# A change to a kernel

A Trainium2 kernel in raw Bass. Each change is traced through the code before it is run; then its result is given, and at the end why.

## The inputs

From the reference program:

~~~python
D_MODEL = 1024
BATCH = 1
SEQ = 1024
DEPTH = 2
N_MIXERS = 2
N_A_LAYERS = (DEPTH + 1) // 2
N_B_LAYERS = DEPTH // 2
A_HEADS = 16
A_HEAD_DIM = 64
A_WIDTH = A_HEADS * A_HEAD_DIM
DILATION_PAIRS = ((128, 1), (512, 4), (2048, 16))
N_DIL = len(DILATION_PAIRS)
A_QBLOCK = 128
A_IN_COLS = N_DIL * 3 * A_WIDTH + A_WIDTH
SSM_INNER = 2 * D_MODEL
SSM_HEAD_DIM = 64
SSM_HEADS = SSM_INNER // SSM_HEAD_DIM
SSM_STATE = 128
SSM_GROUPS = 4
SSM_CONV = 5
SSM_CHUNK = 128
SSM_CONV_DIM = SSM_INNER + 2 * SSM_GROUPS * SSM_STATE
SSM_IN_COLS = SSM_INNER + SSM_CONV_DIM + 2 * SSM_HEADS
DEEPNORM_ALPHA = (2 * DEPTH) ** 0.25
DEEPNORM_BETA = (8 * DEPTH) ** -0.25
LN_EPS = 1e-5
RMS_EPS = 1e-5
kernel_name = "hybrid_dilated_attn_ssd_encoder"
_drawn_inputs = setup_inputs
def setup_inputs(seed: int = 0) -> dict:
    key = jax.random.key(seed)
    ks = jax.random.split(key, 20)
    f32 = jnp.float32
    nrm = lambda k, shape, scale: jax.random.normal(k, shape, f32) * scale
    x = jax.random.normal(ks[0], (BATCH, SEQ, D_MODEL), f32)
    c = jax.random.normal(ks[1], (BATCH, D_MODEL), f32)
    ada_w = nrm(ks[2], (DEPTH, D_MODEL, 3 * D_MODEL), D_MODEL ** -0.5)
    ada_b = nrm(ks[3], (DEPTH, 3 * D_MODEL), 0.02)
    ln_g = 1.0 + nrm(ks[4], (DEPTH, D_MODEL), 0.02)
    ln_b = nrm(ks[5], (DEPTH, D_MODEL), 0.02)
    a_w_in = nrm(ks[6], (N_A_LAYERS, D_MODEL, A_IN_COLS), D_MODEL ** -0.5)
    a_w_out = nrm(ks[7], (N_A_LAYERS, A_WIDTH, D_MODEL), DEEPNORM_BETA * A_WIDTH ** -0.5)
    b_w_in = nrm(ks[8], (N_B_LAYERS, D_MODEL, SSM_IN_COLS), D_MODEL ** -0.5)
    b_conv_w = nrm(ks[9], (N_B_LAYERS, SSM_CONV, SSM_CONV_DIM), SSM_CONV ** -0.5)
    b_conv_b = nrm(ks[10], (N_B_LAYERS, SSM_CONV_DIM), 0.02)
    dt0 = jnp.exp(jax.random.uniform(ks[11], (N_B_LAYERS, 2, SSM_HEADS), f32,
                                     math.log(1e-3), math.log(1e-1)))
    b_dt_bias = dt0 + jnp.log(-jnp.expm1(-dt0))
    b_a_log = jnp.log(jax.random.uniform(ks[12], (N_B_LAYERS, 2, SSM_HEADS), f32, 1.0, 16.0))
    b_d = 1.0 + nrm(ks[13], (N_B_LAYERS, SSM_HEADS), 0.02)
    b_norm_w = 1.0 + nrm(ks[14], (N_B_LAYERS, SSM_INNER), 0.02)
    b_w_out = nrm(ks[15], (N_B_LAYERS, SSM_INNER, D_MODEL), DEEPNORM_BETA * SSM_INNER ** -0.5)
    return {"x": x, "c": c, "ada_w": ada_w, "ada_b": ada_b, "ln_g": ln_g, "ln_b": ln_b,
            "a_w_in": a_w_in, "a_w_out": a_w_out,
            "b_w_in": b_w_in, "b_conv_w": b_conv_w, "b_conv_b": b_conv_b,
            "b_dt_bias": b_dt_bias, "b_a_log": b_a_log, "b_d": b_d,
            "b_norm_w": b_norm_w, "b_w_out": b_w_out}
def setup_inputs(seed=0):
    import zlib
    import numpy as np
    out = dict(_drawn_inputs(seed))
    spreads = {}
    factors = {'ada_b': 4.64, 'b_conv_b': 8.0, 'b_d': 8.0, 'b_norm_w': 8.0}
    for name, (base, spread) in spreads.items():
        noise = np.random.default_rng([zlib.crc32(name.encode()), seed]).standard_normal(out[name].shape)
        drawn = base * np.exp(spread * noise) if base else spread * noise
        out[name] = __import__('jax').numpy.asarray(drawn.astype(out[name].dtype))
    for name, factor in factors.items():
        out[name] = (out[name] * factor).astype(out[name].dtype)
    return out
~~~

## The kernel

This version passes the check below. Parts that the changes do not touch are left out, as marked.

~~~python
from contextlib import ExitStack
import concourse.bass as bass
from concourse import mybir
F32 = mybir.dt.float32
F32R = mybir.dt.float32r
ALU = mybir.AluOpType
ACT = mybir.ActivationFunctionType
P = 128
SEQ = 1024
D = 1024
KT = D // P
HALF = 512
DEPTH = 2
# ... lines 14 to 17 left out
PAIRS = HEADS // 2
DILS = (1, 4, 16)
RADIUS = 64
MASKED = -2.0 ** 100
KC0 = SEQ + 2 * RADIUS
VT2, Q2, K2, VT0, Q0, K0, GATE, VT1, Q1, K1 = range(10)
FIRST_TILES = (VT0, Q0, K0, VT1, Q1, K1)
# ... lines 25 to 32 left out
        g, which = TILE_GROUP[kind]
# ... lines 34 to 72 left out
class Chain:
    def __init__(self, eng, sem, base):
        self.eng, self.sem, self.base, self.n = eng, sem, base, 0
    def link(self, ins):
        self.n += 1
        ins.then_inc(self.sem, 1)
        self.eng.wait_ge(self.sem, self.base + self.n)
def bcast(ap, n):
    return ap.unsqueeze(len(ap.shape)).broadcast_to(list(ap.shape) + [n])
def attention_phase(nc, io, keep):
    with ExitStack() as ctx:
        def sb(name, shape, dt=F32):
            return ctx.enter_context(nc.sbuf_tensor(name, shape, dt))
        def ps(name, shape):
            return ctx.enter_context(nc.psum_tensor(name, shape, F32))
        def sem(name):
            return nc.alloc_semaphore(name)
        ident = keep["ident"]
        nw = sb("num_wide", [P, 6, SEQ])
        num, wide = nw[:, 0:3], nw[:, 3:6]
        w_raw = sb("w_raw", [P, 2, KT, P])
        w_hi, w_lo = sb("w_hi", [P, 2, KT, P], F32R), sb("w_lo", [P, 2, KT, P], F32R)
        with nc.sbuf_tensor("y_last", [P, 2, SEQ], F32R) as y_last:
            pass
        qk2 = sb("qk2", [P, 2, SEQ])
        with nc.sbuf_tensor("a_slot", [P, 2 * SEQ], F32) as a_slot:
            pass
# ... lines 100 to 107 stand in the diff
        slope = sb("slope", [P, 2])
        qscale = sb("qscale", [P, 2])
        prob = sb("prob", [P, 2, HALF])
# ... lines 111 to 116 left out
        bcol = sb("ada_b_cols", [P, 2, 3 * KT])
        ones = sb("ones", [P, 1])
        trunk = keep["trunk"]
# ... lines 120 to 125 stand in the diff
        EIGHTH = 3 * D // 8
        n_rows = nw[:, 3:6].rearrange("p a c -> p (a c)").rearrange("p (k c) -> p k c", k=KT)
        n_acc = n_rows[:, 0, :]
        NE = EIGHTH // P
        pp = ps("pp", [P, 2, HALF])
# ... lines 131 to 141 stand in the diff
        acc = [pp, sp_, tp, op]
        MT = SEQ // P
        W_OUT0 = 10 * PAIRS
# ... lines 145 to 154 left out
        c_in, c_exp, b_in, ones_set = sem("c_in"), sem("c_exp"), sem("b_in"), sem("ones_set")
        a_in, a_used = [sem(f"a_in{i}") for i in range(AR)], sem("a_used")
        g_in, g_used = [sem("g_in0"), sem("g_in1")], sem("g_used")
        n_in, n_used = [sem("n_in0"), sem("n_in1")], sem("n_used")
        x_in = [sem(f"xT_in{i}") for i in range(KT // 2)]
        brow_in = sem("brow_in")
        col_full, mods_ready = sem("col_full"), sem("mods_ready")
        h_made, h_hi, h_lo = [sem("h_made0"), sem("h_made1")], sem("h_hi"), sem("h_lo")
        gate_full, gate_copied, gate_out = sem("gate_full"), sem("gate_copied"), sem("gate_out")
        ncol_full, n_set = sem("ncol_full"), sem("n_set")
        m_step = sem("m_step")
        const_in = sem("const_in")
        w_in = [sem("w_in0"), sem("w_in1")]
        hi_done, lo_done = sem("hi_done"), sem("lo_done")
        pp_full, pp_free = sem("pp_full"), sem("pp_free")
        s_full, s_free = sem("s_full"), sem("s_free")
        tops_begun, p_ready = sem("tops_begun"), sem("p_ready")
        t_full, t_free = sem("t_full"), sem("t_free")
# ... lines 173 to 202 left out
        def programs(block, after):
            @block.sync
            def _(sp):
                def load(n, slot):
                    sp.dma_start(w_raw[:, slot], io["a_w"][n]).then_inc(w_in[slot], 16)
                def stats_out(g):
                    for s in range(2):
                        for h in range(2):
                            r0, p0 = 32 * s + 8 * h + 16 * g, slice(16 * h, 16 * h + 16)
# ... lines 212 to 231 left out
                def weights_out(j):
# ... lines 233 to 237 left out
                    rows = io["merge_rows"].rearrange("g (h t) -> h g t", h=2)
                    for h in range(2):
                        sp.dma_start(wide[HD * h:HD * h + HD], rows[h].partition_broadcast(HD)
# ... lines 241 to 247 stand in the diff
                                 ).then_inc(g_in[k % 2], 16)
                def load_next(e):
                    for half in range(2):
                        src = io["ada_w"][1, HALF * half:HALF * half + HALF, bass.ds(EIGHTH * e, EIGHTH)]
                        sp.dma_start(n_rows[:, 4 * half:4 * half + 4, :],
                                     src.rearrange("(k p) c -> p k c", p=P)).then_inc(n_in[half], 16)
                def load_first(n):
# ... lines 255 to 288 stand in the diff
                sp.wait_ge(gate_copied, 1)
                sp.dma_start(io["gate_row"][0:1, :], g_row).then_inc(gate_out, 16)
                with sp.Fori(0, PAIRS - 1) as j:
                    for f in range(4, 14):
# ... lines 293 to 297 left out
                        sp.wait_ge(lo_done, 10 * j + (6 + f - 1))
                        load(10 * j + (6 + f), f % 2)
                    weights_out(j)
                def load_w_out(k):
                    n = W_OUT0 + k
                    sp.wait_ge(lo_done, n - 1)
# ... lines 304 to 328 left out
                after["load"](sp, 0)
                after["load_constants"](sp)
                for m in range(MT):
# ... lines 332 to 334 left out
                    sp.dma_start(io["x1"][m], x1[:, m]).then_inc(out_sent, 16)
                    if m == 1:
                        after["load"](sp, 1)
# ... lines 338 to 347 stand in the diff
                        pool.wait_ge(wide_in, 32 * j + 32)
                    pool.wait_ge(o_free, 10 * j + 2 + (4, 8, 10)[g])
                    nc.gpsimd.tensor_tensor(wide[:, g, :], wide[:, g, :], num[:, g, :],
                                            ALU.mult).then_inc(num_used, 1)
                def merge(j):
# ... lines 353 to 360 left out
                    y = keep["trunk"][:].rearrange("p (m k i r) -> p k r m i", k=PAIRS, m=SEQ // P, r=16)
                    y = y[:, j] if isinstance(j, int) else y[:, bass.ds(j, 1)].rearrange(
                        "p a r m i -> p (a r) m i")
                    a, b = (t.rearrange("p (r m i) -> p r m i", r=16, m=SEQ // P)
# ... lines 365 to 380 left out
                for k in range(KT):
                    n = W_OUT0 + k
                    pool.wait_ge(hi_done, n + 1)
                    nc.gpsimd.tensor_tensor(wo_lo[:, k, :], w_raw[:, n % 2].rearrange("p k c -> p (k c)"),
                                            wo_hi[:, k, :].bitcast(F32), ALU.subtract).then_inc(lo_done, 1)
# ... lines 386 to 393 left out
            @block.tensor
            def _(pe):
# ... lines 396 to 402 stand in the diff
                                pp[:, par, :], w[:, slot, k, :],
                                keep[h][:, k, half * HALF:(half + 1) * HALF],
                                start=(k == 0 and n == 0), stop=(k == KT - 1 and n == 2))
                    if part == 3:
                        last.then_inc(pp_full, 1)
                def scores(j, d):
                    g, n0, nt = duo_of(d)
                    if d == 0:
                        pe.wait_ge(pp_free, 20 * j + 8)
                    if d == 4:
                        pe.wait_ge(pp_free, 20 * j + 14)
                    if d == 8:
                        pe.wait_ge(pp_free, 20 * j + 20)
                    pe.wait_ge(s_free, UNITS * j + (2 * d + 2))
                    for t in range(nt):
                        n = n0 + t
                        k0, (c, w) = first_key(g, n), score_columns(g, t)
                        for h in range(2):
                            rows = slice(HD * h, HD * h + HD)
                            last = nc.tensor.matmul(sp_[:, h, c:c + w],
                                                    qT[g][rows, P * n:P * n + P],
                                                    kT[g][rows, k0:k0 + w], start=True, stop=True)
                            if t == nt - 1:
                                last.then_inc(s_full, 1)
                def transpose_probs(j, u, at, par):
                    pe.wait_ge(p_ready, UNITS * j + (u + 1))
                    pe.wait_ge(t_free, T0 + at + 1)
# ... lines 430 to 432 left out
                    last.then_inc(t_full, 1)
                def transpose_v(at, par, half, units_done):
                    pe.wait_ge(pp_free, units_done)
                    pe.wait_ge(t_free, at + 1)
                    for c in range(4):
                        c0 = half * HALF + c * P
                        last = nc.tensor.transpose(tp[:, par, c * P:(c + 1) * P],
                                                   vT[:, c0:c0 + P], ident[:])
                    last.then_inc(t_full, 1)
# ... lines 442 to 446 left out
                def transpose_stats(at, par):
                    pe.wait_ge(t_free, at + 1)
                    nc.tensor.transpose(tp[:, par, 0:P], mz[:], ident[:]).then_inc(t_full, 2)
                def transpose_stats_and_sum(j, at, par):
                    pe.wait_ge(t_free, at + 1)
                    nc.tensor.transpose(tp[:, par, 0:P], mz[:], ident[:])
                    pe.wait_ge(n_used, KT * j + 2 * KT)
                    next_sums(par).then_inc(t_full, 2)
                def transpose_early_stats(at, par):
                    pe.wait_ge(t_free, at + 1)
                    nc.tensor.transpose(tp[0:64, par, 0:P], mz[:, 0:64], ident[:]).then_inc(t_full, 2)
                def out_products(m, ks):
                    last = None
                    for k in ks:
                        if m == 0:
                            pe.wait_ge(lo_done, W_OUT0 + k + 1)
                        if k < PAIRS - 1:
                            hi, lo = y_hi[:, m % 2, k, :], y_lo[:, m % 2, k, :]
                        else:
                            hi, lo = (y_last[:, i, m * P:(m + 1) * P] for i in range(2))
# ... lines 467 to 473 left out
                def values(j, d, at):
                    g, n0, nt = duo_of(d)
                    pe.wait_ge(t_free, T0 + at + 3)
# ... lines 477 to 486 left out
                    for t in range(nt):
                        n = n0 + t
                        keys = (n, (n + 1) % 8) if g == 0 else (n,)
                        for i, kt in enumerate(keys):
# ... lines 491 to 498 left out
                def gate_products():
                    for half in range(2):
                        last = nc.tensor.matmul(op[0:1, half, :], ones[:], g_acc[:, half * HALF:(half + 1) * HALF],
# ... lines 502 to 525 stand in the diff
                        next_sums(0).then_inc(ncol_full, 1)
                        scores(0, 0)
                    for part in range(4):
                        project(un, un % 2, un // 2, un // 2 % 2, un % 2, part)
# ... lines 530 to 539 stand in the diff
                        for part in parts:
                            project(20 * j + 12 + u, u % 2, 10 * j + (6 + u // 2), u // 2 % 2, u % 2, part)
                def new_v(j, d, table):
# ... lines 543 to 571 left out
                def last_pair(j):
                    for d in range(DUOS):
# ... lines 574 to 583 left out
                        if d in FIRST_TILE_AT:
                            if d == 5:
                                pe.wait_ge(pp_free, 20 * PAIRS + 2)
# ... lines 587 to 597 left out
                for m in range(1, 4):
                    if m == 1:
                        pe.wait_ge(s_free, UNITS * PAIRS + 2)
                    elif m == 2:
# ... lines 602 to 618 left out
                    after["transpose_x"](pe, k, 0)
                    out_products(MT - 1, (k,)).then_inc(part_done if k < PAIRS - 1 else chunk_done, 1)
            @block.scalar
# ... lines 622 to 637 stand in the diff
                            act.wait_ge(y_done, j + 1)
                        else:
                            act.wait_ge(gate_done, 2 * j + 1)
                        by_r = src.rearrange("p (i r) -> p r i", r=16)
                        nc.scalar.activation(th[:].rearrange("p (r i) -> p r i", r=16), by_r, ACT.Tanh,
                                             scale=0.5)
                        dst = gate[:].rearrange("p (r i) -> p r i", r=16)[:, :, 32 * half:32 * half + 32]
                        put(dst, by_r, scale=0.5).then_inc(pp_free, 1)
                        return
                    g, which = TILE_GROUP[kind]
                    buf = (qT[g], kT[g], vT)[which]
                    kw = {"scale": qscale[:, scale_col:scale_col + 1]} if which == 0 else {}
                    if g == 0 and which > 0:
                        if half == 0:
                            if which == 1:
                                put(buf[:, SEQ + RADIUS:KC0], src[:, 0:RADIUS])
                            ins = put(buf[:, RADIUS:RADIUS + HALF], src)
                        elif which == 1:
                            put(buf[:, 0:RADIUS], src[:, HALF - RADIUS:HALF])
                            ins = put(buf[:, RADIUS + HALF:RADIUS + SEQ], src)
                        else:
                            put(buf[:, 0:RADIUS], src[:, HALF - RADIUS:HALF])
                            ins = put(buf[:, RADIUS + HALF:SEQ], src[:, 0:HALF - RADIUS])
                    elif g == 0:
                        dst = buf[:].rearrange("p (n r i) -> p n i r", n=8, r=16)
                        ins = put(dst[:, 4 * half:4 * half + 4],
                                  src.rearrange("p (n i r) -> p n i r", n=4, r=16), **kw)
                    elif g == 1 and which == 0:
                        dst = buf[:].rearrange("p (r b a i) -> p b i a r", r=4, b=2, a=4)
                        ins = put(dst[:, half], src.rearrange("p (i a r) -> p i a r", a=4, r=4), **kw)
                    else:
                        d = DILS[g]
                        dst = buf[:, 0:SEQ].rearrange("p (r i) -> p i r", r=d)
                        ins = put(dst[:, t0 // d:(t0 + HALF) // d, :],
                                  src.rearrange("p (i r) -> p i r", r=d), **kw)
                    ins.then_inc(pp_free, 1)
# ... lines 674 to 683 left out
                def numerators(j, d):
# ... lines 685 to 691 left out
                    elif g == 1:
# ... lines 693 to 702 left out
                act.sem_inc(pp_free, 2)
# ... lines 704 to 706 left out
                split_hi(0, 0, 1)
                def modulated(dst, k):
                    return nc.scalar.activation(dst, trunk[:, k * D:(k + 1) * D], ACT.Identity,
                                                bias=mods[:, 0, k:k + 1], scale=mods[:, 0, KT + k:KT + k + 1])
                for k in range(KT):
                    if k % 2 == 0:
# ... lines 713 to 732 stand in the diff
                evacuate(0, 11, 1, K1, 1, 0)
                def weights_at(j, f):
                    split_hi(10 * j + (6 + f), f % 2, 5 * j + (3 + f // 2 + 1))
                def unit(j, n, kinds, table):
                    k = kinds[n // 2]
                    if k in (VT2, VT0, VT1) and n % 2 == 0:
                        before = {VT2: None, VT0: ("v", 2, 1), VT1: ("v", 0, 1)}[k]
                        act.wait_ge(t_full, T0 + NT * j + (table[before] + 1 if before else 0))
                    evacuate(j, 20 * j + 12 + n, n % 2, k, n % 2, 0 if k == Q2 else 1)
                def first_duo(j, before):
# ... lines 743 to 749 left out
                    unit(j, 0, STEP_TILES, T_AT)
                STEP_TILES = tuple(range(10))
                first_duo(0, False)
                with act.Fori(0, PAIRS - 1) as j:
                    for d in range(1, DUOS):
                        unit(j, 2 * d - 1, STEP_TILES, T_AT)
# ... lines 756 to 769 left out
                def split_w_out(k):
                    n = W_OUT0 + k
                    act.wait_ge(w_in[n % 2], 16 * (n // 2 + 1))
                    if k == 0:
                        act.wait_ge(pp_full, 20 * PAIRS)
                    put(wo_hi[:, k, :], w_raw[:, n % 2].rearrange("p k c -> p (k c)")).then_inc(hi_done, 1)
                def split_y(m):
                    if m < 2:
                        act.wait_ge(y_done, PAIRS)
                        act.wait_ge(pp_full, 20 * PAIRS - 2 + 2 * m)
# ... lines 780 to 836 left out
            def _(dve):
# ... lines 838 to 852 left out
                def copy_t(ev, at, par, last_pair=False):
                    dve.wait_ge(t_full, at + 1)
# ... lines 855 to 870 left out
                def silu(j, unit, half):
                    dve.wait_ge(pp_free, 20 * j + 12 + unit + 3)
# ... lines 873 to 887 left out
                cm_ = Chain(dve, m_step, 0)
# ... lines 889 to 893 left out
                def weigh_rows(k, acc, src, used):
                    if k == 0:
                        ins = nc.vector.tensor_scalar(acc, src, cond[:, k:k + 1], None, ALU.mult)
                    else:
                        dve.wait_ge(used, k)
                        ins = nc.vector.scalar_tensor_tensor(acc, src, cond[:, k:k + 1], acc, ALU.mult, ALU.add)
                    ins.then_inc(used, 1)
                def weigh_next(e, ks):
                    for k in ks:
                        if k % 4 == 0:
                            dve.wait_ge(n_in[k // 4], 16 * e + 16)
                        if k == 0:
                            ins = nc.vector.tensor_scalar(n_acc, n_acc, cond[:, 0:1], None, ALU.mult)
                        else:
                            dve.wait_ge(n_used, KT * e + k)
                            ins = nc.vector.scalar_tensor_tensor(n_acc, n_rows[:, k, :], cond[:, k:k + 1], n_acc,
                                                                 ALU.mult, ALU.add)
                        ins.then_inc(n_used, 1)
                def columns_next(e, par):
                    return nc.vector.tensor_copy(mods[:, 1, bass.ds(NE * e, NE)], tp[:, par, P:P + NE])
                def gate_row():
                    dve.wait_ge(gate_full, 1)
# ... lines 916 to 950 stand in the diff
                    dve.wait_ge(g_in[k % 2], 16 * (k // 2 + 1))
                    weigh_rows(k, g_acc, g_ring[k % 2], g_used)
                for at in range(2):
                    copy_t(("v", at // 2, at % 2), at, at % 2)
                weigh_next(0, range(KT))
                gate_row()
                for at in range(2, T0):
                    copy_t(("v", at // 2, at % 2), at, at % 2)
# ... lines 959 to 961 left out
                ch0.link(nc.vector.tensor_scalar(slope[:], slope[:], -1.0, None, ALU.mult))
# ... lines 963 to 1005 left out
                dve.wait_ge(b_in, 48)
# ... lines 1007 to 1046 left out
                def normalise(m):
# ... lines 1048 to 1050 left out
                    for n in range(2):
                        ins = nc.vector.tensor_tensor(t[:, n * HALF:(n + 1) * HALF], acc[m % 4][:, n, :],
                                                      gate_r[:, n * HALF:(n + 1) * HALF], ALU.mult)
                    ins.then_inc(acc_free, 1)
# ... lines 1055 to 1091 left out
                lc.link(nc.vector.tensor_tensor(t, t, lng_r, ALU.mult))
                dve.wait_ge(out_ready, MT - 1)
                nc.vector.tensor_tensor(t, t, lnb_r, ALU.add).then_inc(out_ready, 1)
        return programs, {"last_lo": last_lo, "chunk_done": chunk_done, "acc_free": acc_free,
                          "out_ready": out_ready, "out_sent": out_sent, "gate_out": gate_out, "n_set": n_set,
                          "spent": ((hi_done, W_OUT0 + KT), (lo_done, W_OUT0 + KT), (pp_full, 20 * PAIRS),
                                    (pp_free, 20 * PAIRS + 2), (s_full, UNITS * PAIRS),
                                    (s_free, UNITS * PAIRS + 2), (p_ready, UNITS * PAIRS), (tops_begun, UNITS * PAIRS),
                                    (o_full, DUOS * PAIRS), (o_free, DUOS * PAIRS + 2), (y_done, PAIRS),
# ... lines 1101 to 1108 stand in the diff
SH = SSM_INNER // HD
NS = 128
GROUPS = 4
GH = SH // GROUPS
TAPS = 5
CH = SEQ // P
XB = 6
# ... lines 1116 to 1130 left out
def state_space_phase(nc, io, keep, first):
    with ExitStack() as ctx:
        def sb(name, shape, dt=F32):
            return ctx.enter_context(nc.sbuf_tensor(name, shape, dt))
        def ps(name, shape):
            return ctx.enter_context(nc.psum_tensor(name, shape, F32))
        def sem(name):
            return nc.alloc_semaphore(f"{name}_s")
        GW = GH * HD
        W2 = 2 * SH
        w_raw = sb("w_raw_s", [P, KT, P])
        w_hi = sb("w_hi_s", [P, 2, KT, P], F32R)
        w_lo = sb("w_lo_s", [P, 2, KT, P], F32R)
        with nc.sbuf_tensor("w_out_lo_z", [P, 4, D], F32R) as w_out_lo_z:
# ... lines 1145 to 1147 left out
        trunk = keep["trunk"]
# ... lines 1149 to 1152 left out
        with nc.sbuf_tensor("y_hi_2", [P, 2, KT, P], F32R) as y_hi_2:
            pass
        cbm = sb("cbm", [P, CH, 2, P])
        with nc.sbuf_tensor("w_out_lo_r", [P, 4, D], F32R) as w_out_lo_r:
# ... lines 1157 to 1160 left out
        with nc.sbuf_tensor("y_lo_2", [P, 2, KT, P], F32R) as y_lo_2:
# ... lines 1162 to 1165 left out
        with nc.sbuf_tensor("wd2", [P, 2, GW], F32R) as wd2:
# ... lines 1167 to 1177 left out
        pp = ps("pp_s", [P, 2, HALF])
# ... lines 1179 to 1209 left out
        def acc(m, half):
# ... lines 1211 to 1254 left out
        t_full, h_made, h_hi, h_lo = sem("t_full"), sem("h_made"), sem("h_hi"), sem("h_lo")
# ... lines 1256 to 1269 left out
        x_in, t_added, var_ready, root_done = ([sem("x_in0"), sem("x_in1")], sem("t_added"),
# ... lines 1271 to 1306 left out
        def load_w(sp, n):
            wait(sp, "lo_done", n)
# ... lines 1309 to 1316 left out
        def split_lo(pool, n, slot):
            wait(pool, "hi_done", n + 1)
            nc.gpsimd.tensor_tensor(flat(w_lo[:, slot]), flat(w_raw[:]), flat(w_hi[:, slot]).bitcast(F32),
                                    ALU.subtract).then_inc(S["lo_done"], 1)
        def split_hi(act, n, slot):
            act.wait_ge(w_in, 16 * n + 16)
            if not isinstance(n, int) or n > 3:
                wait(act, "pp_full", 2 * n - 2)
            elif n > 1:
                wait(act, "pp_full", n + 1)
            nc.scalar.activation(flat(w_hi[:, slot]), flat(w_raw[:]), ACT.Copy).then_inc(S["hi_done"], 1)
        def transpose_x(pe, k, half):
# ... lines 1329 to 1333 left out
            if n >= 4:
                pe.wait_ge(h_made, n - 3 if n < KT else max(n - 1, KT))
# ... lines 1336 to 1338 left out
            last.then_inc(t_full, 1)
        def modulate(act, k, half):
            n = KT * half + k
            act.wait_ge(t_full, n + 1)
            if half:
                act.wait_ge(h_lo, k + 1)
            nc.scalar.activation(raw[:, k, :], x_bank(n), ACT.Identity, bias=keep["mods"][:, 1, k:k + 1],
                                 scale=keep["mods"][:, 1, KT + k:KT + k + 1]).then_inc(h_made, 1)
        def of_h(name, k, half):
            return keep[name][:, k, half * HALF:(half + 1) * HALF]
        def round_h(act, k, half):
            act.wait_ge(h_made, KT * half + k + 1)
            nc.scalar.activation(of_h("h_hi1", k, half), raw[:, k, :], ACT.Copy).then_inc(h_hi, 1)
        def rest_h(dve, k, half):
            dve.wait_ge(h_hi, KT * half + k + 1)
            nc.vector.tensor_tensor(of_h("h_lo1", k, half), raw[:, k, :], of_h("h_hi1", k, half).bitcast(F32),
                                    ALU.subtract).then_inc(h_lo, 1)
# ... lines 1356 to 1361 left out
        after = {"begin": begin, "load": load_w, "load_constants": load_constants, "split_lo": split_lo,
                 "split_hi": split_hi, "transpose_x": transpose_x, "modulate": modulate, "round": round_h,
                 "rest": rest_h, "round_dt": round_dt, "rest_dt": rest_dt}
        def programs(block):
            @block.sync
            def _(sp):
                def load_rows(j, c):
                    src = io["cum_rows"][c, :, bass.ds(j, 1)].rearrange("d a h t -> d (a h t)")
                    sp.dma_start(rw[:, c % 2].rearrange("p d h t -> p d (h t)"),
                                 src.partition_broadcast(P)).then_inc(rows_in[c % 2], 16)
# ... lines 1372 to 1417 left out
                def load_o(k):
                    if k == 0:
                        wait(sp, "lo_done", 10 * LAST + XB + 4)
# ... lines 1421 to 1450 left out
                def load_x(m):
# ... lines 1452 to 1457 left out
                    sp.dma_start(x_arr[m % 2], io["x1"][m]).then_inc(x_in[m % 2], 16)
# ... lines 1459 to 1532 left out
            def _(pool):
# ... lines 1534 to 1611 left out
                def sum_squares(n):
                    m, c = ORDER[n]
                    pool.wait_ge(squared, n + 1)
                    slot = sqs[:, m % 4:m % 4 + 1, :]
# ... lines 1616 to 1619 left out
                    if c == 0:
                        if m >= 4:
                            pool.wait_ge(tile_full, m - 3)
                        nc.gpsimd.tensor_tensor(slot, sq[:, 0:1], sq[:, 1:2], ALU.add).then_inc(sq_sum, 1)
# ... lines 1624 to 1626 left out
                    nc.gpsimd.tensor_tensor(slot, slot, sq[:, 0:1], ALU.add).then_inc(sq_whole, 1)
# ... lines 1628 to 1642 left out
            def _(pe):
                def project_k(out, slot, half, k):
# ... lines 1645 to 1647 left out
                    if k == KT - 1:
                        last.then_inc(S["pp_full"], 1)
                    return last
                def project(par, tile, slot, half, part):
                    if part == 0:
                        wait(pe, "lo_done", tile + 1)
                    for k in (2 * part, 2 * part + 1):
                        ins = project_k(pp[:, par, :], slot, half, k)
# ... lines 1656 to 1713 left out
                wait(pe, "lo_done", 2)
                pe.wait_ge(h_made, KT)
                for k in range(KT):
                    pe.wait_ge(h_lo, k + 1)
# ... lines 1718 to 1725 left out
                for k in range(KT):
                    pe.wait_ge(h_lo, KT + k + 1)
# ... lines 1728 to 1737 left out
                for u in range(4, UB):
                    wait(pe, "pp_free", u - 3 if u < 6 else u - 1)
# ... lines 1740 to 1764 left out
                def group(j, last):
                    units, free = 20 * j + UB, UB * j + UB
                    def quarter(q):
# ... lines 1768 to 1775 left out
                        ins = project(u % 2, 10 * j + (XB + u // 2), u // 2 % 2, u % 2, q % 4)
# ... lines 1777 to 1820 left out
                def out_products(m, k):
                    n = AT[(m, k // KT)]
                    hi, lo = y_hi[n % 4][:, k % KT, :], y_lo[n % 4][:, k % KT, :]
                    for i, (y, w) in enumerate(((hi, wo_hi(k)), (hi, wo_lo(k)), (lo, wo_hi(k)))):
                        for half in range(2):
                            ins = nc.tensor.matmul(acc(m, half), y, w[:, half * HALF:(half + 1) * HALF],
# ... lines 1827 to 1857 left out
            def _(act):
                def put(dst, src, **kw):
                    return nc.scalar.activation(dst, src, ACT.Copy, **kw)
                def centre(unit, xu, f, half, src):
# ... lines 1862 to 1864 left out
                    if half == 0:
                        nc.scalar.activation(stage[:, f, HALF:HALF + 2], src[:, 0:2], ACT.Identity, scale=0.0,
                                             bias=b)
                        ins = nc.scalar.activation(stage[:, f, 0:HALF], src, ACT.Identity, scale=mid, bias=b)
                    else:
                        ins = nc.scalar.activation(stage[:, f, HALF + 2:SEQ], src[:, 2:HALF], ACT.Identity,
# ... lines 1871 to 1873 left out
                    wait(act, "pp_free", 3 if isinstance(tile, int) and tile == 0 else 2 * tile + 2)
# ... lines 1875 to 2129 left out
            def _(dve):
# ... lines 2131 to 2176 left out
                def convolve(ch, xu, f, half, src=None, beside=None):
# ... lines 2178 to 2186 left out
                    for k in (0, 1, 3, 4):
                        a, b = max(half * HALF + 2 - k, 0), min(half * HALF + HALF + 2 - k, SEQ)
                        out = stage[:, f, a:b]
                        ins = nc.vector.scalar_tensor_tensor(
# ... lines 2191 to 2246 left out
                def first_unit(u, beside=None):
                    f, h = UNIT_AT[u]
                    convolve(ch0, u, f, h, bank(u), beside)
# ... lines 2250 to 2424 left out
def build(nc, io, out):
# ... lines 2426 to 2436 left out
    with ExitStack() as ctx:
        def held(name, shape, dt=F32, scope=ctx):
            return scope.enter_context(nc.sbuf_tensor(name, shape, dt))
        keep = {"mods": held("mods", [P, DEPTH, 3 * KT]), "cond": held("cond", [P, KT]),
                "ident": held("ident", [P, P]),
                }
        with nc.sbuf_tensor("w_out_hi", [P, KT, D], F32R) as w_out_hi:
# ... lines 2444 to 2464 left out
    arrays, io = {}, {}
# ... lines 2466 to 2468 left out
        io[name] = nc.dram_tensor(f"in_{name}", a.shape, F32, kind="ExternalInput").ap()
# ... lines 2470 to 2511 left out
~~~

## The check

Each version is built for the chip and then run in the instruction-level simulator with its race detector on. The run must end, and the outputs must be finite and agree with the reference within bounds. A version can fail by a data race, a semaphore race, a deadlock, NaN or inf, wrong values, a read of memory that it has not written, or a refusal by the build. The simulator fills memory that was never written with NaN and refuses most reads of bytes that still belong to an earlier tile.

## Change 1, to the kernel above

~~~diff
--- before.py
+++ after.py
@@ -100,8 +100,14 @@
         qT0 = sb("qT0", [P, SEQ])
         v = [sb(f"v{g}", [P, 8, P]) for g in range(3)]
         gate = sb("gate", [P, SEQ])
-        qT = [qT0, sb("qT1", [P, SEQ]), qk2[:, 0]]
-        kT = [sb("kT0", [P, KC0]), sb("kT1", [P, SEQ]), qk2[:, 1]]
+        with nc.sbuf_tensor("w_third", [P, KT, P], F32R) as w_third_hi:
+            pass
+        qT1 = sb("qT1", [P, SEQ])
+        with nc.sbuf_tensor("w_third_lo", [P, KT, P], F32R) as w_third_lo:
+            pass
+        kT1 = sb("kT1", [P, SEQ])
+        qT = [qT0, qT1, qk2[:, 0]]
+        kT = [sb("kT0", [P, KC0]), kT1, qk2[:, 1]]
         vT = sb("vT", [P, SEQ])
         th = sb("th_a", [P, HALF])
         bias = sb("bias", [P, 1280])
@@ -120,6 +126,8 @@
         cond, mods = keep["cond"], keep["mods"]
         AR = 4
         a_ring = [nw[:, 2 * i:2 * i + 2].rearrange("p a c -> p (a c)") for i in range(AR - 1)] + [a_slot[:]]
+        QUARTER = 2 * P
+        a_rows = [t.rearrange("p (k s c) -> p k s c", k=4, s=2) for t in a_ring]
         a_acc = qk2[:].rearrange("p a c -> p (a c)")
         g_acc, g_ring = nw[:, 0], [nw[:, 1], nw[:, 2]]
         g_row = trunk[0:1, 6 * D:7 * D]
@@ -131,11 +139,14 @@
         sp_ = ps("sp_", [P, 2, HALF])
         tp = ps("tp", [P, 2, HALF])
         op = ps("op", [P, 2, HALF])
-        PAIR_BANKS = [tp[:, 0], tp[:, 1], op[:, 0], op[:, 1]]
+        PAIR_BANKS = [tp[:, i % 2, 4 * (i // 2):4 * (i // 2) + 4] for i in range(KT // 2)]
+        FIRST_BANKS = [b[:, i] for b in (pp, sp_, op) for i in range(2)]
         h_ring = [prob[:].rearrange("p a c -> p (a c)"), probT[:].rearrange("p a c -> p (a c)"), gate[:],
                   v[2][:].rearrange("p a c -> p (a c)")]
         wo_hi, wo_lo = keep["h_hi0"], keep["h_lo0"]
         y_hi, y_lo = w_hi, w_lo
+        first_hi = [w_hi[:, 1], w_hi[:, 0], w_third_hi[:]]
+        first_lo = [w_lo[:, 1], w_lo[:, 0], w_third_lo[:]]
         gate_r, lng_r, lnb_r = vT[:], kT[1][:], kT[0][:, 0:D]
         x_arr = [qT[0], qT[1]]
         x1 = trunk[:].rearrange("p (m d) -> p m d", m=SEQ // P)
@@ -241,7 +252,7 @@
                                      ).then_inc(wide_in, 16)
                 def load_gate(k):
                     if k < 2:
-                        sp.wait_ge(a_used, KT + 1)
+                        sp.wait_ge(a_used, 4 * KT)
                     else:
                         sp.wait_ge(g_used, k - 1)
                     sp.dma_start(g_ring[k % 2], io["ada_w"][0, P * k:P * k + P, 2 * D:3 * D]
@@ -255,34 +266,50 @@
                     sp.wait_ge(lo_done, n - 1)
                     load(n, n % 2)
                 sp.dma_start(cc[:, 0, :], io["c"]).then_inc(c_in, 16)
-                for k in range(KT):
-                    if k >= AR:
-                        sp.wait_ge(a_used, k - AR + 1)
-                    sp.dma_start(a_ring[k % AR], io["ada_w"][0, P * k:P * k + P, 0:2 * D]
-                                 ).then_inc(a_in[k % AR], 16)
-                    if k == 0:
-                        for n in range(2):
-                            sp.dma_start(bcol[:, n, 0:2 * KT], io["ada_b_cols"][n]).then_inc(b_in, 16)
-                load(0, 0)
-                for i in range(KT // 2):
-                    if i == 1:
-                        load(1, 1)
+                def load_rows(n):
+                    if n >= AR:
+                        sp.wait_ge(a_used, 4 * (n - AR) + 4)
+                    q, r0 = n // 2, n % 2 * HALF
+                    src = io["ada_w"][0, r0:r0 + HALF, 0:2 * D].rearrange("(k p) (s c) -> p k s c", p=P, s=2)
+                    for i in range(2):
+                        sp.dma_start(a_rows[n % AR][:, :, i, :], src[:, :, i, q * QUARTER:(q + 1) * QUARTER]
+                                     ).then_inc(a_in[n % AR], 16)
+                def load_xT(i):
                     sp.dma_start(trunk[:, 2 * i * D:2 * (i + 1) * D],
                                  io["xT"][:, 2 * i:2 * i + 2, :].rearrange("p k t -> p (k t)")
                                  ).then_inc(x_in[i], 16)
+                load_rows(0)
+                for n in range(2):
+                    sp.dma_start(bcol[:, n, 0:2 * KT], io["ada_b_cols"][n]).then_inc(b_in, 16)
+                load_rows(1)
+                load(0, 0)
+                load_xT(0)
+                load(1, 1)
+                load_rows(2)
+                load_rows(3)
+                load_xT(1)
+                load_first(2)
+                load_rows(4)
+                load_rows(5)
+                load_xT(2)
+                load_rows(6)
+                load_rows(7)
+                load_xT(3)
                 for dst, src in ((ident[:], io["ident"]), (bias[:], io["bias"]), (slope[:], io["slope"]),
                                  (qscale[:], io["qscale"])):
                     sp.dma_start(dst, src).then_inc(const_in, 16)
-                load_first(2)
                 load_first(3)
+                load_first(4)
                 for k in range(2):
                     load_gate(k)
                 sp.wait_ge(h_lo, KT)
                 sp.dma_start(g_row, io["ada_b"][:, 0, 2 * D:3 * D]).then_inc(brow_in, 16)
                 for k in range(2, KT):
                     load_gate(k)
+                    if k == 4:
+                        load_first(5)
                 load_next(0)
-                for n in range(4, 10):
+                for n in range(6, 10):
                     load_first(n)
                 sp.dma_start(bcol[:, 1, 2 * KT:3 * KT], io["ada_b"][0, 1, 2 * D:3 * D].rearrange("(k p) -> p k", p=P),
                              allow_slow_non_contiguous=True).then_inc(b_in, 16)
@@ -338,10 +365,13 @@
             @block.gpsimd
             def _(pool):
                 def split_lo(n, slot):
+                    hi, lo = (w_hi[:, slot], w_lo[:, slot])
+                    if isinstance(n, int) and n < 3:
+                        hi, lo = first_hi[n], first_lo[n]
                     pool.wait_ge(hi_done, n + 1)
-                    nc.gpsimd.tensor_tensor(w_lo[:, slot].rearrange("p k c -> p (k c)"),
+                    nc.gpsimd.tensor_tensor(lo.rearrange("p k c -> p (k c)"),
                                             w_raw[:, slot].rearrange("p k c -> p (k c)"),
-                                            w_hi[:, slot].rearrange("p k c -> p (k c)").bitcast(F32),
+                                            hi.rearrange("p k c -> p (k c)").bitcast(F32),
                                             ALU.subtract).then_inc(lo_done, 1)
                 def weigh(j, g):
                     if g == 0:
@@ -396,7 +426,7 @@
                 def project(unit, par, tile, slot, half, part):
                     if part == 0:
                         pe.wait_ge(lo_done, tile + 1)
-                        pe.wait_ge(pp_free, unit + 1)
+                        pe.wait_ge(pp_free, unit - 3 if isinstance(unit, int) and unit in (6, 7) else unit + 1)
                     for k in (2 * part, 2 * part + 1):
                         for n, (w, h) in enumerate(((w_hi, "h_hi0"), (w_hi, "h_lo0"), (w_lo, "h_hi0"))):
                             last = nc.tensor.matmul(
@@ -502,24 +532,33 @@
                                                 start=True, stop=True)
                     last.then_inc(gate_full, 1)
                 pe.wait_ge(ones_set, 1)
-                for i in range(KT // 2):
-                    pe.wait_ge(a_used, KT + i // 2)
+                def pair_sums(i):
+                    pe.wait_ge(a_used, KT * i + KT)
                     for n in range(4):
                         t = KT * (n // 2) + 2 * i + n % 2
                         last = nc.tensor.matmul(PAIR_BANKS[i][:, n:n + 1], a_acc[:, t * P:(t + 1) * P], ones[:],
                                                 start=True, stop=True)
                     last.then_inc(col_full, 1)
-                pe.wait_ge(lo_done, 1)
-                for k in range(KT):
+                def first_products(tile, k):
+                    pe.wait_ge(lo_done, tile + 1)
                     pe.wait_ge(h_lo, k + 1)
+                    hi, lo = first_hi[tile], first_lo[tile]
                     for half in range(2):
-                        for n, (w, h) in enumerate(((w_hi, "h_hi0"), (w_hi, "h_lo0"), (w_lo, "h_hi0"))):
+                        for n, (w, h) in enumerate(((hi, "h_hi0"), (hi, "h_lo0"), (lo, "h_hi0"))):
                             last = nc.tensor.matmul(
-                                pp[:, half, :], w[:, 0, k, :], keep[h][:, k, half * HALF:(half + 1) * HALF],
+                                FIRST_BANKS[2 * tile + half], w[:, k, :],
+                                keep[h][:, k, half * HALF:(half + 1) * HALF],
                                 start=(k == 0 and n == 0), stop=(k == KT - 1 and n == 2))
                         if k == KT - 1:
                             last.then_inc(pp_full, 1)
-                for un in range(2, 12):
+                FIRST_ORDER = (((0, 0), (0, 1), (1, 0)), ((1, 1), (0, 2), (1, 2), (0, 3), (1, 3), (2, 0)),
+                               ((2, 1), (2, 2), (2, 3), (0, 4)),
+                               ((1, 4), (0, 5), (1, 5), (2, 4), (2, 5), (0, 6), (0, 7), (1, 6), (1, 7), (2, 6), (2, 7)))
+                for i in range(KT // 2):
+                    pair_sums(i)
+                    for tile, k in FIRST_ORDER[i]:
+                        first_products(tile, k)
+                for un in range(6, 12):
                     if un == 11:
                         pe.wait_ge(n_used, KT)
                         pe.wait_ge(t_free, T0 + 2)
@@ -530,10 +569,10 @@
                     if un == 8:
                         pe.wait_ge(g_used, KT)
                         gate_products()
-                    if un in (3, 9):
+                    if un in (6, 9):
                         for half in range(2):
-                            at = (0 if un == 3 else 2) + half
-                            transpose_v(at, at % 2, half, (4 if un == 3 else 10))
+                            at = (0 if un == 6 else 2) + half
+                            transpose_v(at, at % 2, half, (4 if un == 6 else 10))
                 FIRST_TILE_AT = {5: (0, 1), 6: (2, 3), 7: (4, 5), 8: (6,)}
                 def proj(j, tiles, u, parts):
                     if u < 2 * tiles:
@@ -622,16 +661,21 @@
             def _(act):
                 def split_hi(n, slot, rounds):
                     act.wait_ge(w_in[slot], rounds * 16)
-                    if not (isinstance(n, int) and n < 2):
+                    dst = w_hi[:, slot]
+                    if isinstance(n, int) and n < 3:
+                        dst = first_hi[n]
+                    elif isinstance(n, int) and n < 5:
+                        act.wait_ge(pp_full, 2 * (n - 3) + 2)
+                    else:
                         act.wait_ge(pp_full, 2 * (n - 2) + 2)
-                    nc.scalar.activation(w_hi[:, slot].rearrange("p k c -> p (k c)"),
+                    nc.scalar.activation(dst.rearrange("p k c -> p (k c)"),
                                          w_raw[:, slot].rearrange("p k c -> p (k c)"),
                                          ACT.Copy).then_inc(hi_done, 1)
                 def put(dst, src, **kw):
                     return nc.scalar.activation(dst, src, ACT.Copy, **kw)
                 def evacuate(j, unit, par, kind, half, scale_col):
                     act.wait_ge(pp_full, unit + 1)
-                    src = pp[:, par, :]
+                    src = FIRST_BANKS[unit] if isinstance(unit, int) and unit < 6 else pp[:, par, :]
                     t0 = half * HALF
                     if kind == GATE:
                         if half == 0:
@@ -713,20 +757,26 @@
                         act.wait_ge(x_in[k // 2], 16)
                         act.wait_ge(mods_ready, k // 2 + 1)
                     modulated(keep["h_hi0"][:, k, :], k).then_inc(h_hi, 1)
-                    if k % 2:
+                    if k:
                         if k >= 4:
                             act.wait_ge(h_lo, k - 3)
                         modulated(h_ring[k % 4], k).then_inc(h_made[1], 1)
-                    if k == 1:
-                        split_hi(1, 1, 1)
+                    if k in (1, 3):
+                        n = k // 2 + 1
+                        split_hi(n, n % 2, n // 2 + 1)
                 act.wait_ge(const_in, 64)
-                for un in range(12):
-                    if un >= 1:
-                        if un - 1 == 6:
-                            act.wait_ge(t_full, 2)
-                        evacuate(0, un - 1, (un - 1) % 2, FIRST_TILES[(un - 1) // 2], (un - 1) % 2, 0)
-                    if un % 2 == 0 and un >= 2:
-                        n = un // 2 + 1
+                def first_unit(u):
+                    evacuate(0, u, u % 2, FIRST_TILES[u // 2], u % 2, 0)
+                for n in (3, 4):
+                    split_hi(n, n % 2, n // 2 + 1)
+                    first_unit(2 * n - 6)
+                    first_unit(2 * n - 5)
+                for u in range(4, 11):
+                    if u == 6:
+                        act.wait_ge(t_full, 2)
+                    first_unit(u)
+                    if u in (7, 9):
+                        n = (u + 3) // 2
                         split_hi(n, n % 2, n // 2 + 1)
                 softmax(0, 0)
                 softmax(0, 1)
@@ -916,35 +966,46 @@
                     dve.wait_ge(brow_in, 16)
                     nc.vector.tensor_tensor(g_row, op[0:1].rearrange("p a b -> p (a b)"), g_row, ALU.add
                                             ).then_inc(gate_copied, 1)
-                for k in range(KT - 1):
-                    dve.wait_ge(a_in[k % AR], 16 * (k // AR + 1))
-                    weigh_rows(k, a_acc, a_ring[k % AR], a_used)
-                dve.wait_ge(a_in[(KT - 1) % AR], 16 * ((KT - 1) // AR + 1))
-                for i in range(2):
-                    weigh_rows(KT - 1, *(b.rearrange("p (s c) -> p s c", s=2)[:, :, HALF * i:HALF * (i + 1)]
-                                         for b in (a_acc, a_ring[(KT - 1) % AR])), a_used)
-                dve.wait_ge(b_in, 32)
+                def weigh_pair(i, half):
+                    n = 2 * i + half
+                    dve.wait_ge(a_in[n % AR], 32 * (n // AR + 1))
+                    acc = a_acc.rearrange("p (s c) -> p s c", s=2)[:, :, i * QUARTER:(i + 1) * QUARTER]
+                    for k in range(4 * half, 4 * half + 4):
+                        src = a_rows[n % AR][:, k % 4]
+                        if k == 0:
+                            ins = nc.vector.tensor_scalar(acc, src, cond[:, 0:1], None, ALU.mult)
+                        else:
+                            dve.wait_ge(a_used, KT * i + k)
+                            ins = nc.vector.scalar_tensor_tensor(acc, src, cond[:, k:k + 1], acc, ALU.mult, ALU.add)
+                        ins.then_inc(a_used, 1)
                 def pair_columns(i):
                     dve.wait_ge(col_full, i + 1)
                     dst, b = (t.rearrange("p (s k) -> p s k", s=3)[:, 0:2, 2 * i:2 * i + 2]
                               for t in (mods[:, 0, :], bcol[:, 0]))
-                    cm_.link(nc.vector.tensor_tensor(dst, PAIR_BANKS[i][:, 0:4].rearrange("p (s k) -> p s k", s=2),
+                    cm_.link(nc.vector.tensor_tensor(dst, PAIR_BANKS[i].rearrange("p (s k) -> p s k", s=2),
                                                      b, ALU.add))
                     nc.vector.tensor_scalar(dst[:, 1], dst[:, 1], 1.0, None, ALU.add).then_inc(mods_ready, 1)
-                    dve.wait_ge(mods_ready, i + 1)
-                for k in range(KT):
-                    if k % 2 == 0:
-                        pair_columns(k // 2)
-                        dve.wait_ge(x_in[k // 2], 16)
-                        if k >= 4:
-                            dve.wait_ge(h_lo, k - 3)
-                        nc.vector.tensor_scalar(h_ring[k % 4], trunk[:, k * D:(k + 1) * D],
-                                                mods[:, 0, KT + k:KT + k + 1], mods[:, 0, k:k + 1],
-                                                ALU.mult, ALU.add).then_inc(h_made[0], 1)
-                    dve.wait_ge(h_made[k % 2], k // 2 + 1)
+                def rest_of_h(k):
+                    dve.wait_ge(h_made[min(k, 1)], max(k, 1))
                     dve.wait_ge(h_hi, k + 1)
                     nc.vector.tensor_tensor(keep["h_lo0"][:, k, :], h_ring[k % 4],
                                             keep["h_hi0"][:, k, :].bitcast(F32), ALU.subtract).then_inc(h_lo, 1)
+                for half in range(2):
+                    weigh_pair(0, half)
+                dve.wait_ge(b_in, 32)
+                pair_columns(0)
+                dve.wait_ge(mods_ready, 1)
+                dve.wait_ge(x_in[0], 16)
+                nc.vector.tensor_scalar(h_ring[0], trunk[:, 0:D], mods[:, 0, KT:KT + 1], mods[:, 0, 0:1],
+                                        ALU.mult, ALU.add).then_inc(h_made[0], 1)
+                rest_of_h(0)
+                for i in range(1, KT // 2):
+                    weigh_pair(i, 0)
+                    rest_of_h(2 * i - 1)
+                    weigh_pair(i, 1)
+                    pair_columns(i)
+                    rest_of_h(2 * i)
+                rest_of_h(KT - 1)
                 dve.wait_ge(const_in, 64)
                 nc.vector.memset(mz[:, 96:P], 0.0).then_inc(s_free, 2)
                 for k in range(KT):
@@ -1101,8 +1162,8 @@
                                     (num_used, 3 * PAIRS), (gate_done, 2 * PAIRS),
                                     (g_step, 2 * (PAIRS - 1)), (cd_ready, PAIRS), (ce_ready, PAIRS),
                                     (cw_ready, PAIRS), (scale_set, PAIRS - 1), (h_hi, KT), (h_lo, KT),
-                                    (a_used, KT + 1), (g_used, KT), (n_used, KT * PAIRS), (h_made[0], KT // 2),
-                                    (h_made[1], KT // 2), (gate_copied, 1), (gate_full, 1),
+                                    (a_used, 4 * KT), (g_used, KT), (n_used, KT * PAIRS), (h_made[0], 1),
+                                    (h_made[1], KT - 1), (gate_copied, 1), (gate_full, 1),
                                     (m_step, 8), (col_full, KT // 2), (mods_ready, KT // 2), (ncol_full, 1),
                                     (c_exp, 1))}
 SSM_INNER = 2 * D
~~~

### Trace

1. Hunks in order.
 - Allocation: `w_third_hi` and `w_third_lo` overlay qT1 and kT1; kT1 is now allocated before kT0.
 - `a_rows` views each ring slot as 4 x 2 x 256.
 - `PAIR_BANKS` become 4-column pieces of tp; `FIRST_BANKS` are pp, sp_, op; `first_hi/lo` are given.
 - `load_gate` waits for a_used 32.
 - SP: eight `load_rows` interleaved with weights and xT; `load_first(4)` and `(5)` move earlier.
 - Pool `split_lo` and ACT `split_hi` pick buffers for n < 3.
 - PE: `project` has a special pp_free count for units 6 and 7; `first_products` covers three tiles; the unit loop starts at 6.
 - ACT: evacuation source, modulation, and order of the first units.
 - DVE: `weigh_pair`, `pair_columns`, `rest_of_h`.
 - Final semaphore counts.

2. Row ring. `weigh_pair(i, half)` uses n = 2i+half and adds four to a_used, so load n is spent at 4n+4. `load_rows(4)` waits for 4, `(5)` for 8, `(7)` for 16: exactly the ends of loads 0, 1 and 3. Each load has two DMAs on one semaphore. Could 32 be met early by a later load? The refill of a slot is issued only after DVE has passed the earlier full wait, so 32 and then 64 need every increment. The Trainium skill's DMA page demands the full count, and it is the full count that is awaited.

3. Shapes. A slot has 2048 floats = 4*2*256. The source slice per s is [128, 4, 256], as is the destination. `acc` takes columns s*1024 + i*256, width 256; `pair_sums(i)` reads t = 8s+2i+{0,1}, the same columns. The k chain waits for `KT * i + k`; k = 0 initialises fresh columns. The total is 32, matching `(a_used, 4 * KT)`.

4. tp pieces. Pairs 0 and 2 share tp bank 0. Can PE write pair 2 while DVE reads pair 0? `pair_sums(2)` waits for a_used 24, raised by `weigh_pair(2, 1)`, which DVE issues after `pair_columns(0)`, whose PSUM read is awaited by `cm_.link`. The same holds for pairs 3 and 1. The first `transpose_v` comes after waits for h_lo 8, which follow every `pair_columns`. No collision. A cleared written-bit does no harm, since each column is a single start/stop product.

5. FIRST_ORDER has 3+6+4+11 = 24 entries. Tile 0: 0,1 / 2,3 / 4 / 5,6,7. Tile 1: 0 / 1,2,3 / none / 4 to 7. Tile 2: none / 0 / 1,2,3 / 4 to 7. Each has k = 0 first and 7 last. The open groups lie in separate banks, so `start` in one clears no other. Completion raises pp_full as units 0 to 5, in order.

6. Is there a cycle between PE and DVE? Before `pair_sums(1)` PE needs h_lo 2; DVE does `rest_of_h(1)` after `weigh_pair(1, 0)` and before waiting for col_full 2. Before `pair_sums(2)` PE needs h_lo 4; `rest_of_h(3)` precedes `pair_columns(2)`. Before `pair_sums(3)` PE needs h_lo 5; `rest_of_h(4)` and `(5)` precede `pair_columns(3)`. Tile 2 at k = 0 needs lo_done 3, from `split_hi(2)` at ACT k = 3, which needs mods_ready 2 (pair 1, already summed). Every need is met by earlier work.

7. SP cycle. `load_first(2)` waits for lo_done 1, from `split_hi(0, 0, 1)`, which waits only for w_in. `load_rows(7)` needs pair 1 weighed, whose rows are issued already. `load_first(4)` needs lo_done 3 (step 6). `load_first(5)`, inside the gate loads, needs lo_done 4, hence pp_full 2, hence h_lo 8; DVE passes h_lo 8 before the gate weighing. It therefore does not depend on the gate loads behind it.

8. Weights. Tile 0 is in w_hi slot 1, tile 1 in slot 0, tile 2 in the third. `split_hi(3)` overwrites slot 1 after pp_full 2; `split_hi(4)` slot 0 after 4; `split_hi(5)` slot 1 after 2*3+2 = 8, once tile 3 is done. Pool's low parts follow hi_done. Raw slots remain n%2, with rounds n//2+1: n = 2 waits for 32, n = 5 for 48, n = 6 for 64. All agree with the loads.

9. Overlay. w_third and qT1 or kT1 are each 1024 floats. Q1 is tile 4 (units 8, 9) and K1 tile 5; ACT writes them after pp_full 9 and 11, when PE has finished tile 2 (6) and Pool's read is behind lo_done 3. a_slot covers qT0 and v[0]; Q0 is evacuated after pp_full 3, which is after PE's a_used 32. gate and v[2], used by h_ring, lie outside these. nw slots are reused by `load_gate` only after a_used 32, and `load_next` follows it on SP.

10. Banks of the first units. pp_free starts at 2. Unit 6 waits for 3 (unit 0 evacuated), unit 7 for 4, unit 8 for 9. Gate products write op after `project(8)`, so units 4 and 5 (7 and 8) are out. `scores(0, 0)` writes sp_ after pp_free 8 and after unit 10's wait for 11. Does ACT stop at unit 6 on t_full 2? PE issues both transposes after `project(6)`, needing only pp_free 4 and t_free; t_free's initial increments are on lines left out, and the thresholds are unchanged. The later transposes at unit 9 wait for pp_free 10, that is unit 7, and t_free from DVE copies after gate weighing, which waits for none of them.

11. h ring. ACT makes k = 1 to 7 in h_made[1]; DVE makes k = 0 in h_made[0]. `rest_of_h(k)` waits for `max(k, 1)`. Reuse at k >= 4 waits for h_lo k-3. The spent counts 1 and 7 agree; m_step still gains four links. g_row is written into trunk only after h_lo 8, when both reads of k = 6 are finished.

12. Operands. DVE's weighing has [128, 2, 256] inputs starting on partition 0, with a [P,1] scalar. `pair_columns` has one PSUM input. The F32R weight destinations are written by ACT and Pool in SBUF. The new names are each written before being read: w_third by `split_hi(2)` and `split_lo(2)`, with PE waiting for lo_done 3.

13. kT0 and kT1 exchange addresses. Total size is unchanged. Whether a second-phase buffer loaded early depended on the old order rests on lines left out; within the attention phase all uses go by name.

14. Weighing: no fault was met in the printed lines. The riskiest access is the third weight buffer over qT1 and kT1, closed by `act.wait_ge(pp_full, unit + 1)` at units 8 and 10; next is tp bank sharing, closed by the link wait. The residual risk is the address exchange of step 13. The forecast is that the run ends with correct values.

Verdict before the run: it passes the check (chance of passing: 84 in 100).

### Result

The version passed the check.

## Why change 1 passed

A near version failed with a semaphore race:

~~~text
SemaphoreRace: DVE (I-3576) waits for semaphore $142 h_made >= 1, which can be met by Activation (I-2867) (incremented it to 1) and also by DVE (I-3574) (incremented it to 2): on hardware the wait may pass after either.
~~~

From that version to this one:

~~~diff
--- before.py
+++ after.py
@@ -171,5 +171,5 @@
         brow_in = sem("brow_in")
         col_full, mods_ready = sem("col_full"), sem("mods_ready")
-        h_made, h_hi, h_lo = sem("h_made"), sem("h_hi"), sem("h_lo")
+        h_made, h_hi, h_lo = [sem("h_made0"), sem("h_made1")], sem("h_hi"), sem("h_lo")
         gate_full, gate_copied, gate_out = sem("gate_full"), sem("gate_copied"), sem("gate_out")
         ncol_full, n_set = sem("ncol_full"), sem("n_set")
@@ -761,5 +761,5 @@
                         if k >= 4:
                             act.wait_ge(h_lo, k - 3)
-                        modulated(h_ring[k % 4], k).then_inc(h_made, 1)
+                        modulated(h_ring[k % 4], k).then_inc(h_made[1], 1)
                     if k in (1, 3):
                         n = k // 2 + 1
@@ -987,5 +987,5 @@
                     nc.vector.tensor_scalar(dst[:, 1], dst[:, 1], 1.0, None, ALU.add).then_inc(mods_ready, 1)
                 def rest_of_h(k):
-                    dve.wait_ge(h_made, k + 1)
+                    dve.wait_ge(h_made[min(k, 1)], max(k, 1))
                     dve.wait_ge(h_hi, k + 1)
                     nc.vector.tensor_tensor(keep["h_lo0"][:, k, :], h_ring[k % 4],
@@ -998,5 +998,5 @@
                 dve.wait_ge(x_in[0], 16)
                 nc.vector.tensor_scalar(h_ring[0], trunk[:, 0:D], mods[:, 0, KT:KT + 1], mods[:, 0, 0:1],
-                                        ALU.mult, ALU.add).then_inc(h_made, 1)
+                                        ALU.mult, ALU.add).then_inc(h_made[0], 1)
                 rest_of_h(0)
                 for i in range(1, KT // 2):
@@ -1163,6 +1163,6 @@
                                     (g_step, 2 * (PAIRS - 1)), (cd_ready, PAIRS), (ce_ready, PAIRS),
                                     (cw_ready, PAIRS), (scale_set, PAIRS - 1), (h_hi, KT), (h_lo, KT),
-                                    (a_used, 4 * KT), (g_used, KT), (n_used, KT * PAIRS), (h_made, KT),
-                                    (gate_copied, 1), (gate_full, 1),
+                                    (a_used, 4 * KT), (g_used, KT), (n_used, KT * PAIRS), (h_made[0], 1),
+                                    (h_made[1], KT - 1), (gate_copied, 1), (gate_full, 1),
                                     (m_step, 8), (col_full, KT // 2), (mods_ready, KT // 2), (ncol_full, 1),
                                     (c_exp, 1))}
~~~

The weakest place is the hand-over of the modulated rows to DVE. DVE makes row 0 in `h_ring[0]` and ACT makes rows 1 to 7. Both engines are released by `mods_ready` 1, and nothing orders ACT's row 1 against DVE's row 0.

The near version counted both on one `h_made`. Its `dve.wait_ge(h_made, k + 1)` at k = 0 could be met by ACT's increment or by DVE's own. The message says this: DVE (I-3576) waits for >= 1, met by Activation (I-2867) or by DVE (I-3574). On a chip, DVE could pass on ACT's count and subtract before its own write of row 0 had landed. The Vector engine page says that program order alone does not make such a read-after-write safe. That outcome is not run.

Here DVE increments only `h_made[0]` and ACT only `h_made[1]`. The wait `dve.wait_ge(h_made[min(k, 1)], max(k, 1))` asks for DVE's 1 at k = 0 and ACT's k-th increment for k = 1 to 7. The spent counts are 1 and `KT - 1`, that is 7. The kernel before the change also kept one semaphore per engine, split by even and odd k.

The rule behind the message: an increment that a wait did not count, and that could meet it in place of one that it counted, must be ordered after the wait or after the increments that it counted.

The trace in hindsight. Step 11 decided it: "ACT makes k = 1 to 7 in h_made[1]; DVE makes k = 0 in h_made[0]". It checked the counts but did not say what a shared semaphore would do, and step 14 ranked the third weight buffer above it.

Step 13 is false in "kT0 and kT1 exchange addresses". kT1 takes kT0's old start, but kT0, of 1152 floats, now starts 1024 floats past it, where kT1 formerly began 1152 past it. Step 14's "address exchange" repeats this.

Step 10 rested on the initial `t_free` increments and step 13 on second-phase buffers, both left out. The pass settles both doubts for the simulator only.

To carry over. When a change moves one item of a sequence to another engine, list which engine makes each increment and whether each one that a wait does not count is ordered after the wait or after the increments that it counts; here one semaphore per producing engine closes it.
